# A change to a kernel

A Trainium2 kernel in Tile for eight cores. Each change is traced through the code before it is run; then its result is given, and at the end why.

## The inputs

From the reference program:

~~~python
D_MODEL = 1024
BATCH = 1
SEQ = 512
DEPTH = 1
HEAD_DIM = 64
RWKV_HEADS = 8
RWKV_WIDTH = RWKV_HEADS * HEAD_DIM
ATT_Q_HEADS = 8
ATT_KV_HEADS = 2
ATT_GROUP = ATT_Q_HEADS // ATT_KV_HEADS
ATT_WIDTH = ATT_Q_HEADS * HEAD_DIM
KV_WIDTH = ATT_KV_HEADS * HEAD_DIM
WINDOW = 128
BLOCK = 128
DECAY_LORA = 32
ICLR_LORA = 32
GATE_LORA = 96
D_FF = 2816
N_BRANCH = 2
RMS_EPS = 1e-6
GN_EPS = 64e-5
RWKV_COLS = 3 * RWKV_WIDTH + DECAY_LORA + ICLR_LORA + GATE_LORA
ATT_COLS = ATT_WIDTH + 2 * KV_WIDTH
GATE_COLS = N_BRANCH * D_MODEL
IN_COLS = RWKV_COLS + ATT_COLS + GATE_COLS
kernel_name = "rwkv7_swa_sink_macaron_hybrid"
_first_inputs = setup_float32
_narrow_inputs = setup_float32
~~~

The reference program's inputs, by name, type and shape, before any split over the cores:

~~~text
x: bfloat16 [1, 512, 1024]
ffn1_norm: bfloat16 [1, 1024]
ffn1_w_gate: bfloat16 [1, 1024, 2816]
ffn1_w_up: bfloat16 [1, 1024, 2816]
ffn1_w_down: bfloat16 [1, 2816, 1024]
mix_norm: bfloat16 [1, 1024]
w_in: bfloat16 [1, 1024, 4512]
rwkv_mu: bfloat16 [1, 1696]
rwkv_w0: bfloat16 [1, 512]
rwkv_w_lora_up: bfloat16 [1, 32, 512]
rwkv_a0: bfloat16 [1, 512]
rwkv_a_lora_up: bfloat16 [1, 32, 512]
rwkv_g_lora_up: bfloat16 [1, 96, 512]
rwkv_k_k: bfloat16 [1, 512]
rwkv_k_a: bfloat16 [1, 512]
rwkv_r_k: bfloat16 [1, 8, 64]
rwkv_ln_w: bfloat16 [1, 512]
rwkv_ln_b: bfloat16 [1, 512]
attn_q_norm: bfloat16 [1, 64]
attn_k_norm: bfloat16 [1, 64]
attn_sinks: bfloat16 [1, 8]
w_branch_rwkv: bfloat16 [1, 512, 1024]
w_branch_attn: bfloat16 [1, 512, 1024]
w_out: bfloat16 [1, 1024, 1024]
ffn2_norm: bfloat16 [1, 1024]
ffn2_w_gate: bfloat16 [1, 1024, 2816]
ffn2_w_up: bfloat16 [1, 1024, 2816]
ffn2_w_down: bfloat16 [1, 2816, 1024]
final_norm: bfloat16 [1, 1024]
~~~

## The kernel

This version passes the check below. Parts that the changes do not touch are left out, as marked.

~~~python
import contextlib
from concourse import mybir, bass
RG = [list(range(8))]
BF = mybir.dt.bfloat16
F32 = mybir.dt.float32
U16 = mybir.dt.uint16
ACT = mybir.ActivationFunctionType
OP = mybir.AluOpType
AX = mybir.AxisListType
EXP_SET = "exp_and_others"
D, T, FF, NW = 1024, 512, 352, 800
MT = [(0, 128), (128, 128), (256, 96)]
def input_shard_spec():
    s = ("core_a", "core_b", "hbm")
    spec = {}
    for f in ("ffn1", "ffn2"):
        spec[f + "_w_gate"] = (None, None, s)
        spec[f + "_w_up"] = (None, None, s)
        spec[f + "_w_down"] = (None, s, None)
    for n in ("rwkv_w0", "rwkv_a0", "rwkv_k_k", "rwkv_k_a", "rwkv_ln_w", "rwkv_ln_b", "attn_sinks"):
        spec[n] = (None, s)
    spec["rwkv_r_k"] = (None, s, None)
# ... lines 23 to 25 left out
def kernel(tc, ins, outs):
# ... lines 27 to 29 left out
    V, G = nc.vector, nc.gpsimd
    with tc.sbuf_pool(name="sb", bufs=1) as sb, tc.sbuf_pool(name="tmp", bufs=2) as tp, tc.psum_pool(
        name="psb", bufs=6
    ) as ppb, tc.psum_pool(name="psa", bufs=2) as ppa:
        def bank(name, dt=F32, tag="b"):
            pool = ppb if tag == "b" else ppa
            return pool.tile([128, 512] if dt == F32 else [128, 1024], dt, name=name, tag=tag)
        def late(inst, after):
            tc.add_manual_dep(
                inst.ins, after.ins.name,
                mybir.DependencyInfo(mybir.DependencyClass.Sync, mybir.DependencyReason.DATA), reason="late",
            )
        def const_mask(name, shape, dt, steps):
            t = sb.tile(shape, dt, name=name)
            G.memset(t[:], 1.0)
            for pat, cop, base, cm in steps:
                G.affine_select(
                    out=t[:], in_=t[:], pattern=pat, compare_op=cop, fill=0.0, base=base, channel_multiplier=cm
                )
            return t
        ident = const_mask("ident", [128, 128], BF, [([[-1, 128]], OP.is_equal, 0, 1)])
        ones = sb.tile([128, 128], BF, name="ones")
        V.memset(ones[:], 1.0)
        onew = sb.tile([128, 512], BF, name="onew", tag="f2a")
        V.memset(onew[:], 1.0)
        onef = sb.tile([128, 128], F32, name="onef")
        V.memset(onef[:], 1.0)
        dcol = sb.tile([128, 1], BF, name="dcol")
        V.memset(dcol[:], 1.0 / D)
        avg = sb.tile([128, 1], F32, name="avg")
        V.memset(avg[:], 1.0 / 128)
        mhalf = sb.tile([128, 8], F32, name="mhalf")
        V.memset(mhalf[:], -0.5)
        identf = sb.tile([128, 128], F32, name="identf")
# ... lines 64 to 66 left out
        xt = [sb.tile([128, D], BF, name=f"x{i}", tag=f"x{i}") for i in range(4)]
# ... lines 68 to 70 left out
        def load_ffn(f, after=None):
            ds = []
            for nm in ("gate", "up"):
                t = sb.tile([128, 8, FF], BF, name=f"{f}{nm}", tag=f"w{nm}")
# ... lines 75 to 78 left out
            t = sb.tile([128, 3, D], BF, name=f"{f}down", tag="wdown")
            ds.append(nc.sync.dma_start(t[:, 0:2, :], ins[f"{f}_w_down"][0, 0:256, :].rearrange("(k p) d -> p k d", p=128)))
            ds.append(nc.sync.dma_start(t[0:96, 2, :], ins[f"{f}_w_down"][0, 256:352, :]))
            w[f + "down"] = t
            if after is not None:
                for d in ds:
                    late(d, after)
        rows = sb.tile([32, 128], BF, name="rows")
# ... lines 87 to 95 left out
        xo = sb.tile([64, D], BF, name="xo")
        nc.sync.dma_start(xo[:], ins["x"][0, bass.ds(pid * 64, 64), :])
        win = sb.tile([128, 8, NW], BF, name="win")
        wsrc = ins["w_in"][0].rearrange("(k p) c -> p k c", p=128)
        nc.sync.dma_start(win[:, :, 192:352], wsrc[:, :, 1536:1696])
        for j in range(3):
            nc.sync.dma_start(win[:, :, j * 64 : j * 64 + 64], wsrc[:, :, bass.ds(pid * 64 + j * 512, 64)])
        brow = sb.tile([1, 768], BF, name="brow")
        for j in range(3):
# ... lines 105 to 113 left out
        wza = sb.tile([65, 128], BF, name="wza")
# ... lines 115 to 119 left out
        wgl = sb.tile([96, 64], BF, name="wgl")
        nc.sync.dma_start(wgl[:], ins["rwkv_g_lora_up"][0])
        nc.sync.dma_start(win[:, :, 352:416], wsrc[:, :, bass.ds(pid * 64 + 1696, 64)])
        kvh = nc.sync.snap(pid // 4)
        nc.sync.dma_start(win[:, :, 416:480], wsrc[:, :, bass.ds(kvh * 64 + 2208, 64)])
        nc.sync.dma_start(win[:, :, 480:544], wsrc[:, :, bass.ds(kvh * 64 + 2336, 64)])
        for j in range(2):
            nc.sync.dma_start(
                win[:, :, 544 + j * 128 : 672 + j * 128], wsrc[:, :, bass.ds(pid * 128 + 2464 + j * 1024, 128)]
            )
        frow = sb.tile([1, D], BF, name="frow")
# ... lines 131 to 137 left out
        amask = sb.tile([128, 2, 256], BF, name="amask")
# ... lines 139 to 143 left out
        sel = sb.tile([128, 4, 64], BF, name="sel")
        G.memset(sel[:], 0.0)
        vb, qvb = (sb.tile([128, 4, 128], BF, name=n) for n in ("vb", "qvb"))
        gl = sb.tile([128, 4, 128], F32, name="gl")
        yg = sb.tile([128, 4, 128], BF, name="yg")
# ... lines 149 to 151 left out
        for n in ("LakT", "AT0", "A0", "MrbT", "MrkT"):
            pw_out[n] = sb.tile([128, 4, 128], BF, name=n)
            G.memset(pw_out[n][:], 0.0)
        def bc(ap, n=4):
            return ap.unsqueeze(1).to_broadcast([ap.shape[0], n, ap.shape[1]])
        E_ = mybir.EngineType
        order = tc.manual_schedule(engines={E_.PE, E_.Activation, E_.DVE, E_.Pool})
        order.__enter__()
        selb = sb.tile([128, 16], F32, name="selb")
# ... lines 161 to 163 left out
        pairm = sb.tile([128, 2, 64], F32, name="pairm")
        for h in range(2):
            V.tensor_tensor(pairm[:, h, :], identf[:, 0:64], identf[:, 64:128], OP.add)
        def warm(src, n):
            wu = bank("wu", tag="a")
            for _ in range(n):
                n_ = src.shape[-1]
                mm(wu[:, 0:n_], lhsT=ident[:], rhs=src, start=True, stop=True, skip_group_check=True)
# ... lines 172 to 174 left out
        cols = sb.tile([128, 32], F32, name="cols")
# ... lines 176 to 179 left out
        ss1 = sb.tile([128, 4], F32, name="ss1")
        xps = [bank(f"xps{k}", BF) for k in range(4)]
        for i in range(4):
            junk = tp.tile([128, D], BF, name="junk", tag="j2")
# ... lines 184 to 190 left out
        rs1 = sb.tile([128, 4], F32, name="rs1")
        V.tensor_scalar(ss1[:], ss1[:], 1.0 / D, 1e-6, OP.mult, OP.add)
        G.tensor_tensor(rs1[:], ss1[:], mhalf[:, 0:4], OP.pow)
        xn = [sb.tile([128, 4, T], BF, name=f"xn{h}", tag=f"xe{h}") for h in range(2)]
        for k in range(8):
            src = xps[k // 2][:, (k % 2) * 512 : (k % 2) * 512 + 512]
            if k % 2 == 1:
                act(xn[k // 4][:, k % 4, :], src, ACT.Copy, scale=cols[:, k : k + 1])
            else:
                V.tensor_scalar(xn[k // 4][:, k % 4, :], src, cols[:, k : k + 1], None, OP.mult)
        rb1 = sb.tile([128, T], F32, name="rb1")
        def make_rb1():
            dg1 = sb.tile([128, 4, 128], F32, name="dg1", tag="f2a")
            prb = bank("prb", tag="a")
            for i in range(4):
                V.tensor_scalar(dg1[:, i, :], identf[:], rs1[:, i : i + 1], None, OP.mult)
                mm(prb[:, i * 128 : i * 128 + 128], lhsT=onef[:], rhs=dg1[:, i, :], start=(i == 0), stop=(i == 3))
            act(rb1[:], prb[:], ACT.Copy)
        hs_last = [None]
        def ffn(f, rhs, rb, recv, cc, first=None, khalf=False, after_silu=None):
            ps_, hs, sgs = {}, [], []
            for mi in range(3):
                ps_["gate", mi] = bank(f"pgate{mi}")
            for ks in (range(4), range(4, 8)) if khalf else ():
                for mi, (m0, mn) in enumerate(MT):
                    for k in ks:
                        mm(
                            ps_["gate", mi][0:mn, :], lhsT=w[f + "gate"][:, k, m0 : m0 + mn], rhs=rhs(k),
                            start=(k == 0), stop=(k == 7),
                        )
            for nm in ("gate", "up"):
                for mi, (m0, mn) in enumerate(MT):
# ... lines 223 to 225 left out
                    if nm == "up" or not khalf:
                        for k in range(8):
                            mm(p[0:mn, :], lhsT=w[f + nm][:, k, m0 : m0 + mn], rhs=rhs(k), start=(k == 0), stop=(k == 7))
                    if first is not None:
                        first()
                        first = None
                    if nm == "gate":
                        tg = sb.tile([128, T], F32, name="tg", tag=f"ft{mi}")
# ... lines 234 to 236 left out
                        sgs.append(tg)
                        if mi == 2 and after_silu is not None:
                            after_silu()
                    else:
                        h = sb.tile([128, T], BF, name=f"ffh{mi}")
                        V.tensor_tensor(
                            h[0:mn, :].rearrange("p (i s q) -> p s i q", i=4, s=8),
                            sgs[mi][0:mn, :].rearrange("p (s i q) -> p s i q", i=4, s=8),
                            p[0:mn, :].rearrange("p (s i q) -> p s i q", i=4, s=8), OP.mult,
                        )
                        hs.append(h)
                        hs_last[0] = hs[0]
            for q in range(4):
                part = sb.tile([128, 4, 256], BF, name=f"part{q}")
                pds_ = [bank("pd") for a in range(2)]
                def down(a, mis):
                    for ii in range(2):
                        i = 2 * a + ii
                        for mi in mis:
                            m0, mn = MT[mi]
                            mm(
                                pds_[a][:, ii * 256 : ii * 256 + 256], lhsT=hs[mi][0:mn, i * 128 : i * 128 + 128],
                                rhs=w[f + "down"][0:mn, mi, q * 256 : q * 256 + 256],
                                start=(mi == 0 and ii == 0), stop=True, skip_group_check=True,
                            )
                def evac(a):
                    dst = part[:, 2 * a : 2 * a + 2, :].rearrange("p i d -> p (i d)")
                    if a == 0:
                        V.tensor_copy(dst, pds_[a][:])
                    else:
                        act(dst, pds_[a][:], ACT.Copy)
                if q == 0:
                    for mis in ((0, 1), (2,)):
                        for a in range(2):
                            down(a, mis)
                    evac(0)
                    evac(1)
                else:
                    for a in range(2):
                        down(a, range(3))
                        evac(a)
                inc = cc.remote_dma_broadcast_einops(
                    recv[q][:].rearrange("p i d -> p (i d)"), part[:].rearrange("p i d -> p (i d)"),
                    remote_sem=cc.sems[q], rearrange="R (S q) F -> S (R q) F",
                )
                cc.wait_inc(cc.sems[q], inc, acquire=[recv[q][:]])
        def new_recv(n):
            return [sb.tile([128, 4, 256], BF, name=f"recv{n}{q}", tag=f"recv{q}") for q in range(4)]
        def new_every(n):
            return (
                [sb.tile([128, T, 4], BF, name=f"ev{n}{h}", tag=f"ev{h}" if n == 1 else f"xe{h}") for h in range(2)],
                sb.tile([128, 8, 64], F32, name=f"rbn{n}"),
            )
        recv = new_recv(1)
        ev1, rbm = new_every(1)
        c1s = contextlib.ExitStack()
        c1 = c1s.enter_context(
            tc.collective(replica_groups=RG, shared_outs=[t[:] for t in (*recv, *ev1, rbm)], sems=7)
        )
        ffn("ffn1", lambda k: xn[k // 4][:, k % 4, :], rb1, recv, c1, make_rb1, after_silu=lambda: nc.scalar.preload_act_table_set(EXP_SET))
        rt_ps2 = bank("rt_ps2", BF, "a")
        nc.tensor.transpose(rt_ps2[:, 0:32], rows[:], ident[0:32, 0:32])
        V.tensor_copy(cols[:, 8:32], rt_ps2[:, 8:32])
        icol = sb.tile([128, 2], F32, name="icol")
        V.tensor_scalar(icol[:], cols[:, 24:26], -1.0, 1.0, OP.mult, OP.add)
        ps1 = [bank(f"ps1{h}") for h in range(2)]
        for k in range(8):
            mm(
                ps1[k // 4][:, k % 4 * 64 : k % 4 * 64 + 64], lhsT=xo[:, k * 128 : k * 128 + 128], rhs=ident[0:64, 0:64],
                start=(k % 4 == 0), stop=True, skip_group_check=True,
            )
        hb_last = [None]
        def send_half(cc, s0, ps, half, gcol, ev, sq):
            pv = ps[half][:, 0:256].rearrange("p (k t) -> p k t", k=4)
            hb = sb.tile([128, 64, 4], BF, name=f"hb{half}")
            V.tensor_tensor(
                hb[:].rearrange("p t k -> p k t"), pv,
                cols[:, gcol + half * 4 : gcol + half * 4 + 4].unsqueeze(2).to_broadcast([128, 4, 64]), OP.mult,
            )
            inc = cc.remote_dma_broadcast_einops(
                ev[half][:].rearrange("p (r t) k -> p r (t k)", r=8), hb[:].rearrange("p t k -> p (t k)"),
                remote_sem=cc.sems[s0 + half], repeat="R p f -> S p R f",
            )
            cc.wait_inc(cc.sems[s0 + half], inc, acquire=[ev[half][:]])
            hb_last[0] = hb
            act(sq[:, half * 4 : half * 4 + 4, :], pv, ACT.Square)
        def send_rstd(cc, s0, sq, rb, mid, pre=None):
            pm = bank("pm", tag="a")
            for k in range(8):
                mm(pm[0:64, 0:1], lhsT=sq[:, k, :], rhs=dcol[:], start=(k == 0), stop=(k == 7))
            if pre is not None:
                pre()
            rs = sb.tile([64, 1], F32, name="rs")
            V.tensor_scalar(rs[:], pm[0:64, 0:1], 1e-6, None, OP.add)
            G.tensor_tensor(rs[:], rs[:], mhalf[0:64, 0:1], OP.pow)
            dg = sb.tile([64, 64], F32, name="dg")
            V.tensor_scalar(dg[:], identf[0:64, 0:64], rs[:], None, OP.mult)
            pr_ = bank("prb2", tag="a")
            mm(pr_[:, 0:64], lhsT=onef[0:64, :], rhs=dg[:], start=True, stop=True)
            mid()
            rl = sb.tile([128, 64], F32, name="rl")
            V.tensor_copy(rl[:], pr_[:, 0:64])
            inc = cc.remote_dma_broadcast_einops(
                rb[:], rl[:], remote_sem=cc.sems[s0 + 2], repeat="R p f -> S p R f"
            )
            cc.wait_inc(cc.sems[s0 + 2], inc, acquire=[rb[:]])
        pb1 = bank("pb1", tag="b")
        mm(pb1[:], lhsT=ones[0:1, :], rhs=brow[:, 0:512], start=True, stop=True)
        bcv = sb.tile([128, 512], BF, name="bcv")
        act(bcv[:], pb1[:], ACT.Copy)
        pb2 = bank("pb2", tag="b")
        mm(pb2[:, 0:129], lhsT=ones[0:1, :], rhs=brow[:, 512:641], start=True, stop=True)
        bcl = sb.tile([128, 129], F32, name="bcl")
        act(bcl[:], pb2[:, 0:129], ACT.Copy)
        MU, KK, KA, RK, QN, KN = (bcv[:, a:b] for a, b in ((0, 192), (192, 256), (256, 320), (320, 384), (384, 448), (448, 512)))
        fnb = sb.tile([128, 512], BF, name="fnb")
        pb3 = bank("pb3", tag="b")
        for hh in range(2):
            mm(
                pb3[hh * 64 : hh * 64 + 64, :], lhsT=ones[0:1, 0:64], rhs=frow[:, hh * 512 : hh * 512 + 512],
                start=True, stop=True,
            )
        act(fnb[:], pb3[:], ACT.Copy)
        x1f = sb.tile([128, 512], F32, name="x1f")
        sq1 = sb.tile([128, 8, 64], BF, name="sq", tag="sq")
        def sum_shard(q):
            for e in range(2):
                o = ps1[q // 2][:, (2 * q + e) % 4 * 64 : (2 * q + e) % 4 * 64 + 64]
                for i in range(4):
                    mm(o, lhsT=recv[q][:, i, e * 128 : e * 128 + 128], rhs=sel[:, i, :], start=False, stop=True, skip_group_check=True)
        def htok(k, i):
            return ev1[k // 4][:, i * 128 : i * 128 + 128, k % 4]
        def hall(k):
            return ev1[k // 4][:, :, k % 4]
        def t4(name, dt=BF):
            return sb.tile([128, 4, 64], dt, name=name)
        def b4(ap):
            return ap.unsqueeze(2).to_broadcast([128, 4, 64])
        def flat(t):
            return t[:].rearrange("p a b -> p (a b)")
        def gate_mm(p, j, ks):
            for k in ks:
                mm(p[:], lhsT=win[:, k, 544 + j * 128 : 672 + j * 128], rhs=hall(k), start=(k == 0), stop=(k == 7))
        def pl1_mm(ks):
            for k in ks:
                mm(pl1[0:64, :], lhsT=win[:, k, 192:256], rhs=hall(k), start=(k == 0), stop=(k == 7))
        def prk_mm(j, ks):
            for ii in range(2):
                for k in ks:
                    mm(
                        prk[j][:, ii * 192 : ii * 192 + 192], lhsT=htok(k, 2 * j + ii), rhs=win[:, k, 0:192],
                        start=(k == 0 and ii == 0), stop=True, skip_group_check=True,
                    )
        shp1 = sb.tile([64, T + 1], F32, name="shp1")
        lt = sb.tile([65, T], BF, name="lt")
        G.memset(lt[64:65, :], 1.0)
        G.memset(shp1[:, 0:1], 0.0)
        sum_shard(0)
        sum_shard(1)
        send_half(c1, 4, ps1, 0, 8, ev1, sq1)
        sum_shard(2)
        sum_shard(3)
        send_half(c1, 4, ps1, 1, 8, ev1, sq1)
        warm(win[:, 0, 0:512], 4)
        pl1 = bank("pl1")
        prk = [bank(f"prk{j}") for j in range(2)]
        def first_half():
            pl1_mm(range(2, 4))
        def before():
            warm(win[:, 0, 0:512], 3)
            pl1_mm(range(2))
        send_rstd(c1, 4, sq1, rbm, first_half, before)
        c1s.close()
        snk8 = sb.tile([128, 1], F32, name="snk8")
        V.tensor_scalar(snk8[:], bcl[:, 128:129], 8.0, None, OP.mult)
        qkn = sb.tile([64, 1], F32, name="qkn")
        V.tensor_tensor(qkn[:], cols[0:64, 26:27], cols[0:64, 27:28], OP.mult)
        for h in range(2):
            act(x1f[:, h * 256 : h * 256 + 256], ps1[h][:, 0:256], ACT.Copy)
        gsrc = sb.tile([128, 2, 8, 64], BF, name="gsrc", tag="frow")
        gall = [sb.tile([128, 8, 64], BF, name=f"gall{j}") for j in range(2)]
        yAll = sb.tile([128, 8, 64], BF, name="yAll")
        yRll = sb.tile([128, 8, 64], BF, name="yRll")
        ev2, rb2 = new_every(2)
        ycc = contextlib.ExitStack()
        cy = ycc.enter_context(
            tc.collective(
                replica_groups=RG, shared_outs=[gall[0][:], gall[1][:], yAll[:], yRll[:], ev2[0][:], ev2[1][:], rb2[:]], sems=7
            )
        )
        def a2a(n, dst, src):
            inc = cy.remote_dma_broadcast_einops(dst, src, remote_sem=cy.sems[n], rearrange="R P S F -> S P R F")
            cy.wait_inc(cy.sems[n], inc, acquire=[dst])
        rbf = rbm[:].rearrange("p r t -> p (r t)")
        rt = sb.tile([128, 4], F32, name="rt")
        sho1 = sb.tile([64, T], F32, name="sho1", tag="x0")
        pm_ = sb.tile([128, 4, 192], BF, name="pmu", tag="brow")
        rkv = sb.tile([128, 4, 192], F32, name="rkv")
        def prk_src(i):
            return prk[i // 2][:, (i % 2) * 192 : (i % 2) * 192 + 192]
        pl1_mm(range(4, 8))
        prk_mm(0, range(8))
        prt = bank("prt", tag="a")
        for i in range(4):
            mm(prt[:, i : i + 1], lhsT=rbf[:, i * 128 : i * 128 + 128], rhs=avg[:], start=(i == 0), stop=(i == 3))
        prk_mm(1, range(8))
        V.tensor_tensor(shp1[:, 1 : T + 1], pl1[0:64, :], rbf[0:64, :], OP.mult)
        act(sho1[:], shp1[:, 0:T], ACT.Copy, scale=cols[0:64, 24:25])
        gate_inst = V.tensor_copy(rt[:], prt[:, 0:4])
        rtq = sb.tile([128, 4], F32, name="rtq")
        V.scalar_tensor_tensor(sho1[:], shp1[:, 1 : T + 1], icol[0:64, 0:1], sho1[:], OP.mult, OP.add)
        act(lt[0:32, :], sho1[0:32, :], ACT.Tanh)
        V.tensor_copy(lt[32:64, :], sho1[32:64, :])
        for i in range(4):
            V.scalar_tensor_tensor(pm_[:, i, :], prk_src(i), rt[:, i : i + 1], MU, OP.mult, OP.mult)
        pqk = [None, None]
        def qk_mm(j, iis=(0, 1)):
            if 0 in iis:
                pqk[j] = bank(f"pqk{j}", tag="a")
            for ii in iis:
                for k in range(8):
                    mm(
                        pqk[j][:, ii * 192 : ii * 192 + 192], lhsT=htok(k, 2 * j + ii), rhs=win[:, k, 352:544],
                        start=(k == 0), stop=(k == 7),
                    )
        shp2 = sb.tile([96, T + 1], F32, name="shp2")
        sho2 = sb.tile([96, T], F32, name="sho2", tag="x2")
        G.memset(shp2[:, 0:1], 0.0)
        pza = bank("pza")
        for i in range(4):
            mm(pza[:, i * 128 : i * 128 + 128], lhsT=lt[:, i * 128 : i * 128 + 128], rhs=wza[:], start=(i == 0), stop=(i == 3))
        pds = []
        for j in range(2):
            pd_ = bank("pds")
            pds.append(pd_)
            mm(pd_[:, 0:384], lhsT=dsh[:], rhs=pm_[:, 2 * j : 2 * j + 2, :].rearrange("p a b -> p (a b)"), start=True, stop=False)
            if j == 0:
                mm(pd_[:, 192:384], lhsT=esh[:], rhs=pm_[:, 0, :], start=False, stop=True)
            else:
                mm(pd_[:, 0:384], lhsT=esh[:], rhs=pm_[:, 1:3, :].rearrange("p a b -> p (a b)"), start=False, stop=True)
        th = sb.tile([128, 4, 128], F32, name="th", tag="f2a")
        act(flat(th), pza[:], ACT.Tanh, scale=0.5)
        for i in range(4):
            act(rkv[:, i, :], prk_src(i), ACT.Copy, scale=rt[:, i : i + 1])
        lw = t4("lw")
        CW = -0.5 * 0.6065306597126334
        V.tensor_scalar(lw[:], th[:, :, 0:64], 1.0, CW, OP.add, OP.mult)
        aa = t4("aa", F32)
        V.tensor_scalar(aa[:], th[:, :, 64:128], 1.0, 0.5, OP.add, OP.mult)
        lwf = flat(lw)
        pc1 = bank("pc1")
        mm(pc1[:, 0:256], lhsT=up_s[:], rhs=lwf, start=True, stop=True)
        mm(pc1[:, 256:512], lhsT=up_i[:], rhs=lwf, start=True, stop=True)
        pc2 = bank("pc2")
        mm(pc2[:, 0:256], lhsT=lo_s[:], rhs=lwf, start=True, stop=True)
        mm(pc2[0:64, 256:512], lhsT=ones[:, 0:64], rhs=lwf, start=True, stop=True)
        pl2 = bank("pl2", tag="a")
        for k in range(8):
            mm(pl2[0:96, :], lhsT=win[:, k, 256:352], rhs=hall(k), start=(k == 0), stop=(k == 7))
        qk_mm(0)
        for j in range(2):
            V.tensor_tensor(
                rkv[:, 2 * j : 2 * j + 2, :], rkv[:, 2 * j : 2 * j + 2, :], pds[j][:, 0:384].rearrange("p (a b) -> p a b", a=2), OP.add
            )
        r_, k_, v_ = rkv[:, :, 0:64], rkv[:, :, 64:128], rkv[:, :, 128:192]
        kkr = t4("kkr", F32)
        V.tensor_tensor(kkr[:], k_, bc(KK), OP.mult)
        E2 = sb.tile([128, 2, 4, 64], BF, name="E2")
        act(E2[:].rearrange("p c a b -> p (c a b)"), pc1[:], ACT.Exp)
        kq = t4("kq", F32)
        act(kq[:], kkr[:], ACT.Square)
        En = t4("En")
        act(flat(En), pc1[:, 256:512], ACT.Exp, scale=-1.0)
        act(shp2[:, 1 : T + 1], pl2[0:96, :], ACT.Copy)
        Ex, Ei = E2[:, 0, :, :], E2[:, 1, :, :]
        kss = sb.tile([128, 4], F32, name="kss")
        ta = t4("ta", F32)
        G.tensor_scalar(ta[:], aa[:], -1.0, None, OP.add)
        G.tensor_tensor(ta[:], ta[:], bc(KA), OP.mult)
        V.tensor_reduce(kss[:], kq[:], AX.X, OP.add)
        V.tensor_scalar(kss[:], kss[:], 1e-24, None, OP.max)
        kin = sb.tile([128, 4], F32, name="kin")
        TR1 = sb.tile([128, 4, 128], BF, name="TR1")
        TR2 = sb.tile([128, 4, 192], BF, name="TR2")
        G.tensor_tensor(TR1[:, :, 64:128], r_, Ei, OP.mult)
        G.tensor_tensor(kin[:], kss[:], mhalf[:, 0:4], OP.pow)
        G.tensor_tensor(shp2[:, 1 : T + 1], shp2[:, 1 : T + 1], rbf[0:96, :], OP.mult)
        qkv = sb.tile([128, 4, 192], F32, name="qkv")
        qsq = sb.tile([128, 4, 128], F32, name="qsq", tag="part2")
        qf = sb.tile([128, 4, 2], F32, name="qf")
        def qk_raw(j):
            act(qsq[:, 2 * j : 2 * j + 2, :], pqk[j][:, 0:384].rearrange("p (a b) -> p a b", a=2)[:, :, 0:128], ACT.Square)
            act(qkv[:, 2 * j : 2 * j + 2, :].rearrange("p a b -> p (a b)"), pqk[j][:, 0:384], ACT.Copy)
        Er = t4("Er")
        act(flat(Er), pc2[:, 0:256], ACT.Exp)
        Pc = sb.tile([64, 2, 64], F32, name="Pc")
        act(flat(Pc), pc2[0:64, 320:448], ACT.Exp)
        k2 = t4("k2", F32)
        V.scalar_tensor_tensor(k2[:], ta[:], 1.0, k_, OP.add, OP.mult)
        e1 = t4("e1", F32)
        bbr = t4("bbr", F32)
        e2 = t4("e2", F32)
        V.scalar_tensor_tensor(e1[:], kkr[:], -1.0, Ex, OP.mult, OP.mult)
        V.tensor_tensor(bbr[:], kkr[:], aa[:], OP.mult)
        V.tensor_tensor(e2[:], bbr[:], En[:], OP.mult)
        V.tensor_tensor(TR2[:, :, 64:128], k2[:], En[:], OP.mult)
        V.tensor_tensor(TR1[:, :, 0:64], e1[:], b4(kin[:]), OP.mult)
        V.tensor_tensor(TR2[:, :, 0:64], e2[:], b4(kin[:]), OP.mult)
        act(sho2[:], shp2[:, 0:T], ACT.Copy, scale=cols[0:96, 25:26])
        act(TR2[:, :, 128:192], TR2[:, :, 0:64], ACT.Copy)
        Kh, Bh = t4("Kh"), t4("Bh")
        dP = sb.tile([64, 2, 64], F32, name="dP")
        rkk = t4("rkk", F32)
        G.tensor_tensor(Kh[:], k2[:], Er[:], OP.mult)
        G.tensor_tensor(rkk[:], r_, k2[:], OP.mult)
        G.tensor_tensor(rkk[:], rkk[:], bc(RK), OP.mult)
        G.tensor_tensor(Bh[:], bbr[:], Er[:], OP.mult)
        G.tensor_tensor(Bh[:], Bh[:], b4(kin[:]), OP.mult)
        G.tensor_tensor(dP[:], Pc[:], bc(ident[0:64, 0:64], 2), OP.mult)
        V.scalar_tensor_tensor(rtq[:], rt[:], 1.0 / 64, rt[:], OP.mult, OP.mult)
        vm = sb.tile([128, 4], F32, name="vm")
        V.tensor_reduce(vm[:], v_, AX.X, OP.add)
        V.tensor_scalar(vm[:], vm[:], 1.0 / 64, None, OP.mult)
        vc = t4("vc")
        V.tensor_tensor(vc[:], v_, b4(vm[:]), OP.subtract)
        pts = [bank(f"pt{j}", BF) for j in range(3)]
        Ts = [
            sb.tile([128, 4, 128], BF, name=f"T{j}", **({"tag": "x1"} if j == 0 else {})) for j in range(3)
# ... lines 565 to 576 left out
        bon = sb.tile([128, 4], F32, name="bon")
# ... lines 578 to 580 left out
        def pair_mm(lhs, rhs, sl):
            p = bank("pw")
            for i in range(4):
                mm(p[:, i * 128 : i * 128 + 128], lhsT=lhs[sl, i, :], rhs=rhs[sl, i, :], start=True, stop=True)
            return p
        def pair_mask(p, mask, name):
            o = pw_out[name]
            V.copy_predicated(o[:], bc(mask[:].bitcast(U16)), p[:].rearrange("p (a b) -> p a b", a=4))
            return o
# ... lines 590 to 593 left out
        AT = pair_mask(pAT, up_s, "AT0")
        A = pair_mask(pA0, lo_s, "A0")
# ... lines 596 to 600 left out
        gths = [sb.tile([128, T], F32, name=f"gth{j}", tag=f"ft{j}") for j in range(2)]
        X = sb.tile([128, 4, 128], BF, name="X")
# ... lines 603 to 608 left out
        def cp(eng, o, i):
            if eng == "a":
                act(o, i, ACT.Copy)
            else:
                V.tensor_copy(o, i)
        qkT = sb.tile([64, 2, T], BF, name="qkT", tag="x3")
        pqt = [None, None]
        def qk_transpose(c, src):
            pqt[c] = bank("pqt", BF, "a")
            for i in range(4):
                nc.tensor.transpose(pqt[c][0:64, i * 128 : i * 128 + 128], src[:, i, :], ident[:])
        def qk_evac(c):
            if c == 0:
                act(qkT[:, 0, :], pqt[0][0:64, 0:512], ACT.Copy, scale=qkn[:])
            else:
                act(qkT[:, 1, :], pqt[1][0:64, 0:512], ACT.Copy)
        pscs = [None, None]
        def scores(j, iis=(0, 1)):
            if 0 in iis:
                pscs[j] = bank("psc", tag="a")
            psc = pscs[j]
            for ii in iis:
                i = 2 * j + ii
                mm(psc[:, ii * 256 : ii * 256 + 256], lhsT=ident[:], rhs=amask[:, int(i == 0), :], start=(ii == 0), stop=True, skip_group_check=True)
                c0 = 128 if i == 0 else 0
                mm(
                    psc[:, ii * 256 + c0 : ii * 256 + 256], lhsT=qkT[:, 0, i * 128 : i * 128 + 128],
                    rhs=qkT[:, 1, i * 128 - 128 + c0 : i * 128 + 128], start=False, stop=True, skip_group_check=True,
                )
        mx = sb.tile([128, 4], F32, name="mx")
        nmx = sb.tile([128, 4], F32, name="nmx")
        pr = sb.tile([128, 4, 256], BF, name="pr", tag="xo")
        den = sb.tile([128, 4], F32, name="den")
        esk = sb.tile([128, 4], F32, name="esk")
        def row_max(j, iis=(0, 1)):
            for ii in iis:
                i = 2 * j + ii
                V.tensor_reduce(mx[:, i : i + 1], pscs[j][:, ii * 256 : ii * 256 + 256], AX.X, OP.max)
            if 1 in iis:
                js = slice(2 * j, 2 * j + 2)
                V.tensor_scalar(nmx[:, js], mx[:, js], snk8[:], -0.125, OP.max, OP.mult)
        def exps(j, iis=(0, 1)):
            for i in (2 * j + ii for ii in iis):
                act(pr[:, i, :], pscs[j][:, i % 2 * 256 : i % 2 * 256 + 256], ACT.Exp, bias=nmx[:, i : i + 1], scale=0.125, accum_out=den[:, i : i + 1])
        def probs():
            act(esk[:], nmx[:], ACT.Exp, bias=bcl[:, 128:129])
            V.tensor_tensor(den[:], den[:], esk[:], OP.add)
            V.reciprocal(den[:], den[:])
        prT = sb.tile([128, 4, 2, 128], BF, name="prT", tag="recv1")
        yA = sb.tile([128, 8, 64], BF, name="yA")
# ... lines 659 to 684 left out
        def qk_norm():
            rt2 = rt[:].unsqueeze(2).to_broadcast([128, 4, 2])
            V.tensor_reduce(qf[:], qsq[:].rearrange("p a (c b) -> p a c b", c=2), AX.X, OP.add)
            V.tensor_tensor(qf[:], qf[:], rtq[:].unsqueeze(2).to_broadcast([128, 4, 2]), OP.mult)
            V.tensor_scalar(qf[:], qf[:], 1e-6, None, OP.add)
            qff = qf[:].rearrange("p a c -> p (a c)")
            G.tensor_tensor(qff, qff, mhalf[:, 0:8], OP.pow)
        def qk_scale():
            rt2 = rt[:].unsqueeze(2).to_broadcast([128, 4, 2])
            V.tensor_tensor(qf[:], qf[:], rt2, OP.mult)
            G.tensor_tensor(kb[:], qkv[:, :, 64:128], qf[:, :, 1:2].to_broadcast([128, 4, 64]), OP.mult)
            G.tensor_tensor(qraw[:], qkv[:, :, 0:64], qf[:, :, 0:1].to_broadcast([128, 4, 64]), OP.mult)
            G.tensor_tensor(vb[:, :, bass.ds(gpar * 64, 64)], qkv[:, :, 128:192], b4(rt[:]), OP.mult)
        yR = sb.tile([128, 8, 64], BF, name="yR")
        sgb = sb.tile([96, T], BF, name="sgb")
        gt, qv = t4("gt", F32), t4("qv", F32)
        for lev in range(7):
            cur, xbs, nx = [(t_[1], t_[2], t_[3]) for t_ in st], [], []
            for s in range(2):
                _, ATs, As = cur[s]
                na = None
                if lev < 6:
                    na = bank("na")
                    for ii in range(2):
                        mm(na[:, ii * 128 : ii * 128 + 128], lhsT=As[:, ii, :], rhs=ATs[:, ii, :], start=True, stop=True)
                if lev < 5:
                    for ii in range(2):
                        mm(na[:, 256 + ii * 128 : 384 + ii * 128], lhsT=ATs[:, ii, :], rhs=As[:, ii, :], start=True, stop=True)
                nx.append(na)
            if lev == 0:
                for s in range(2):
                    for ii in range(2):
                        i = 2 * s + ii
                        mm(st[s][1][:, ii, 64:128], lhsT=LakT[:, i, :], rhs=vc[:, i, :], start=False, stop=True, skip_group_check=True)
            for s in range(2):
                xb = tp.tile([128, 2, 128], BF, name="xb", tag=f"xb{s}")
                xbs.append(xb)
                if lev < 6:
                    nxt = tp.tile([128, 4, 128], BF, name="nxt", tag=f"nxt{s}")
                    st[s][2], st[s][3] = nxt[:, 0:2, :], nxt[:, 2:4, :]
                    w_ = 512 if lev < 5 else 256
                    if s == 0:
                        cp("a", flat(nxt)[:, 0:w_], nx[s][:, 0:w_])
                cp("va"[s] if lev in (1, 2, 3) else "av"[s] if lev == 6 else "v", flat(xb), st[s][0][:, 0:256])
                if lev < 6 and s == 1:
                    cp("a", flat(nxt)[:, 0:w_], nx[s][:, 0:w_])
# ... lines 731 to 751 left out
            for s in range(2):
                pxv, ATs, _ = cur[s]
                for ii in range(2):
                    mm(pxv[:, ii, :], lhsT=ATs[:, ii, :], rhs=xbs[s][:, ii, :], start=False, stop=True, skip_group_check=True)
            if lev == 0:
                qk_norm()
# ... lines 758 to 781 left out
        W = lambda i: X[:, i, 0:64]
        Z = lambda i: X[:, i, 64:128]
        pG = bank("pG")
        GT = sb.tile([64, 2, 64], F32, name="GT")
# ... lines 786 to 790 left out
        S = sb.tile([64, 3, 64], F32, name="S")
        Sb = sb.tile([64, 3, 64], BF, name="Sb")
        def state(c):
            o = pH[0:64, c * 64 : c * 64 + 64]
            mm(o, lhsT=GT[:, c - 1, :], rhs=S[:, c - 1, :], start=False, stop=True, skip_group_check=True)
            if c < 2:
                V.tensor_copy(S[:, c, :], o)
                V.tensor_copy(Sb[:, c, :], S[:, c, :])
            else:
                V.tensor_copy(Sb[:, c, :], o)
        V.tensor_copy(S[:, 0, :], pH[0:64, 0:64])
# ... lines 802 to 804 left out
        pYs, yrs = [], sb.tile([128, 4], F32, name="yrs")
        ysq, yss = t4("ysq", F32), sb.tile([128, 4], F32, name="yss")
        def y_bank(i):
            return pYs[max(i - 1, 0)][:, (i == 1) * 64 : (i == 1) * 64 + 64]
        def y_start(i):
            if i != 1:
                pYs.append(bank("pY"))
            y = y_bank(i)
            mm(y, lhsT=MrkT[:, i, :], rhs=vc[:, i, :], start=(i != 1), stop=True, skip_group_check=True)
            mm(y, lhsT=MrbT[:, i, :], rhs=Z(i), start=False, stop=True, skip_group_check=True)
        def y_state(i):
            mm(y_bank(i), lhsT=QT[:, i, :], rhs=Sb[:, i - 1, :], start=False, stop=True, skip_group_check=True)
        def y_sq(i):
            act(ysq[:, i, :], y_bank(i), ACT.Square, accum_out=yss[:, i : i + 1])
        def y_pow(a, b):
            V.tensor_scalar(yss[:, a:b], yss[:, a:b], 1.0 / 64, 64e-5, OP.mult, OP.add)
            G.tensor_tensor(yrs[:, a:b], yss[:, a:b], mhalf[:, a:b], OP.pow)
        def y_gain(i):
            o = yg[:, i, :].rearrange("p (e c) -> p e c", e=2)
            V.tensor_tensor(o, bc(y_bank(i), 2), gl[:, i, :].rearrange("p (e c) -> p e c", e=2), OP.mult)
        def send_gate(j):
            act(gsrc[:, j], gths[j][:].rearrange("p (s t) -> p s t", s=8), ACT.Tanh, scale=0.5)
            a2a(j and 3, gall[j][:], gsrc[:, j])
        QT = sb.tile([64, 4, 128], BF, name="QT")
# ... lines 829 to 847 left out
        y_sq(3)
        exps(0, (0,))
        y_pow(0, 3)
        y_pow(3, 4)
        exps(0, (1,))
        gate_mm(pgt[1], 1, range(1, 4))
        exps(1)
        for i in range(4):
            y_gain(i)
        pyt = [bank(f"pyt{h}") for h in range(2)]
        dgy = sb.tile([128, 4, 128], BF, name="dgy")
        for i in range(4):
            V.tensor_scalar(dgy[:, i, :], ident[:], yrs[:, i : i + 1], None, OP.mult)
            o = pyt[i // 2][:, i % 2 * 128 : i % 2 * 128 + 128]
            mm(o, lhsT=qvb[:, i, :], rhs=ident[:], start=(i % 2 == 0), stop=True, skip_group_check=True)
        for i in range(4):
            o = pyt[i // 2][:, i % 2 * 128 : i % 2 * 128 + 128]
            mm(o, lhsT=yg[:, i, :], rhs=dgy[:, i, :], start=False, stop=True, skip_group_check=True)
        probs()
        yRf = yR[:].rearrange("p a b -> p (a b)")
        act(yRf[:, 0:256], pyt[0][:, 0:256], ACT.Copy, scale=0.5)
        act(yRf[:, 256:512], pyt[1][:, 0:256], ACT.Copy, scale=0.5)
        for i in range(4):
            V.tensor_scalar(pr[:, i, :], pr[:, i, :], den[:, i : i + 1], None, OP.mult)
        a2a(2, yRll[:], yR[:])
        gate_mm(pgt[1], 1, range(4, 8))
        V.tensor_tensor(gths[1][:], pgt[1][:], rbf, OP.mult)
        attend()
        a2a(1, yAll[:], yA[:])
        wb = [sb.tile([128, 4, D], BF, name=f"wb{j}") for j in range(2)]
        for j, n in enumerate(("w_branch_rwkv", "w_branch_attn")):
            late(nc.sync.dma_start(wb[j][:], ins[n][0].rearrange("(j p) d -> p j d", p=128)), gate_inst)
        wo = sb.tile([128, 8, D], BF, name="wo")
        late(nc.sync.dma_start(wo[:], ins["w_out"][0].rearrange("(k p) d -> p k d", p=128)), gate_inst)
        load_ffn("ffn2", gate_inst)
        pA = [bank(f"pA{h}", tag="a") for h in range(2)]
        pR = bank("pR")
        yps = [sb.tile([128, 4, 64], BF, name=f"yp{j}") for j in range(2)]
        def pair_sum(j, y):
            v = y[:].rearrange("p (j e) t -> p j e t", e=2)
            V.tensor_tensor(yps[j][:], v[:, :, 0, :], v[:, :, 1, :], OP.add)
        def branch(p, j, dts, d0=0):
            for dt in dts:
                for r in range(4):
                    mm(
                        p[:, (dt - d0) * 64 : (dt - d0) * 64 + 64], lhsT=wb[j][:, r, dt * 128 : dt * 128 + 128], rhs=yps[j][:, r, :],
                        start=(dt == d0 and r == 0), stop=True, skip_group_check=True,
                    )
        def gated(p, j, half, name, c0=None):
            c0 = half * 256 if c0 is None else c0
            m = sb.tile([128, 4, 64], BF, name=f"{name}{half}")
            V.scalar_tensor_tensor(
                m[:], gall[j][:, half * 4 : half * 4 + 4, :], 1.0,
                p[:, c0 : c0 + 256].rearrange("p (k t) -> p k t", k=4), OP.add, OP.mult,
            )
            return m
        def proj_out(ms, ks, dts):
            for k in ks:
                for dt in dts:
                    mm(
                        ps2[dt // 4][:, dt % 4 * 64 : dt % 4 * 64 + 64], lhsT=wo[:, k, dt * 128 : dt * 128 + 128], rhs=ms[k // 4][:, k % 4, :],
                        start=False, stop=True, skip_group_check=True,
                    )
        pair_sum(0, yRll)
        branch(pR, 0, range(8))
        ps2 = [bank(f"ps2{h}") for h in range(2)]
        for h in range(2):
            mm(ps2[h][:, 0:256], lhsT=identf[:], rhs=x1f[:, h * 256 : h * 256 + 256], start=True, stop=True, skip_group_check=True)
        mR = [gated(pR, 0, h, "mR") for h in range(2)]
        pair_sum(1, yAll)
        mA = []
        for h in range(2):
            branch(pA[h], 1, range(4 * h, 4 * h + 4), 4 * h)
            m = gated(pA[h], 1, h, "mA", 0)
            V.tensor_tensor(m[:], m[:], mR[h][:], OP.add)
            mA.append(m)
        proj_out(mA, range(4), range(8))
        x2f = sb.tile([128, 512], F32, name="x2f", tag="x1f")
        sq2 = sb.tile([128, 8, 64], BF, name="sq2", tag="sq")
        for half in range(2):
            proj_out(mA, range(4, 8), range(4 * half, 4 * half + 4))
            send_half(cy, 4, ps2, half, 16, ev2, sq2)
        for h in range(2):
            act(x2f[:, h * 256 : h * 256 + 256], ps2[h][:, 0:256], ACT.Copy)
        x3 = []
        def residual():
            x3.extend(bank(f"x3{c}", tag="a") for c in range(2))
            for c in range(2):
                for h in range(2):
                    for j in range(2):
                        dt = 4 * h + 2 * c + j
                        mm(
                            x3[c][h * 64 : h * 64 + 64, j * 128 : j * 128 + 128], lhsT=x2f[:, dt * 64 : dt * 64 + 64], rhs=identf[:],
                            start=(j == 0), stop=True, skip_group_check=True,
                        )
        warm(win[:, 0, 0:512], 6)
        send_rstd(cy, 4, sq2, rb2, residual)
        ycc.close()
        recv2 = new_recv(2)
        oall = [sb.tile([128, 8, 256], BF, name=f"oall{h}", tag=f"ev{h}") for h in range(2)]
        c2s = contextlib.ExitStack()
        c2 = c2s.enter_context(tc.collective(replica_groups=RG, shared_outs=[t[:] for t in (*recv2, *oall)], sems=6))
        ffn("ffn2", lambda k: ev2[k // 4][:, :, k % 4], rb2[:].rearrange("p r t -> p (r t)"), recv2, c2, khalf=True)
        fss = sb.tile([128, 2], F32, name="fss")
        for q in (0, 1, 2, 3):
            hp = q // 2 * 64
            for i in range(4):
                mm(
                    x3[q % 2][hp : hp + 64, 0:256], lhsT=sel[:, i, :], rhs=recv2[q][:, i, :],
                    start=False, stop=True, skip_group_check=True,
                )
            if q >= 2:
                fj = tp.tile([128, 256], F32, name="fj", tag="j2")
                act(fj[:], x3[q % 2][:, 0:256], ACT.Square, accum_out=fss[:, q - 2 : q - 1])
        pf = bank("pf")
        for c in range(2):
            mm(pf[:, 0:1], lhsT=pairm[:].rearrange("p a b -> p (a b)"), rhs=fss[:, c : c + 1], start=(c == 0), stop=(c == 1))
        fr = sb.tile([128, 1], F32, name="fr")
        V.tensor_scalar(fr[:], pf[:, 0:1], 1.0 / D, 1e-6, OP.mult, OP.add)
        G.tensor_tensor(fr[:], fr[:], mhalf[:, 0:1], OP.pow)
        ob = sb.tile([128, 512], BF, name="ob")
        odst = outs[0][0].rearrange("(r p) (h c x) -> h c p r x", p=64, h=2, c=2)
        for c in range(2):
            cs = slice(c * 256, c * 256 + 256)
            V.scalar_tensor_tensor(ob[:, cs], x3[c][:, 0:256], fr[:], fnb[:, cs], OP.mult, OP.mult)
            inc = c2.remote_dma_broadcast_einops(oall[c][:], ob[:, cs], remote_sem=c2.sems[4 + c], repeat="R p f -> S p R f")
            c2.wait_inc(c2.sems[4 + c], inc, acquire=[oall[c][:]])
        c2s.close()
        for c in range(2):
            for h in range(2):
                (nc.sync if h else nc.scalar).dma_start(odst[h, c], oall[c][h * 64 : h * 64 + 64])
        order.__exit__(None, None, None)
~~~

## The check

Each version is built for the chip and then run in the instruction-level simulator with its race detector on. The run must end, and the outputs must be finite and agree with the reference within bounds. A version can fail by a data race, a semaphore race, a deadlock, NaN or inf, wrong values, a read of memory that it has not written, or a refusal by the build. The simulator fills memory that was never written with NaN and refuses most reads of bytes that still belong to an earlier tile. Tile gives a tile its slot at its first write; tiles of one tag take their slots in the order in which the code first writes them, while other ready work may be reordered; a deadlock over slots is found when the kernel is built.

## Change 1, to the kernel above

~~~diff
--- before.py
+++ after.py
@@ -380,8 +380,8 @@
         def pl1_mm(ks):
             for k in ks:
                 mm(pl1[0:64, :], lhsT=win[:, k, 192:256], rhs=hall(k), start=(k == 0), stop=(k == 7))
-        def prk_mm(j, ks):
-            for ii in range(2):
+        def prk_mm(j, ks, iis=(0, 1)):
+            for ii in iis:
                 for k in ks:
                     mm(
                         prk[j][:, ii * 192 : ii * 192 + 192], lhsT=htok(k, 2 * j + ii), rhs=win[:, k, 0:192],
@@ -439,16 +439,14 @@
         prt = bank("prt", tag="a")
         for i in range(4):
             mm(prt[:, i : i + 1], lhsT=rbf[:, i * 128 : i * 128 + 128], rhs=avg[:], start=(i == 0), stop=(i == 3))
-        prk_mm(1, range(8))
+        prk_mm(1, range(8), (0,))
         V.tensor_tensor(shp1[:, 1 : T + 1], pl1[0:64, :], rbf[0:64, :], OP.mult)
         act(sho1[:], shp1[:, 0:T], ACT.Copy, scale=cols[0:64, 24:25])
-        gate_inst = V.tensor_copy(rt[:], prt[:, 0:4])
-        rtq = sb.tile([128, 4], F32, name="rtq")
         V.scalar_tensor_tensor(sho1[:], shp1[:, 1 : T + 1], icol[0:64, 0:1], sho1[:], OP.mult, OP.add)
         act(lt[0:32, :], sho1[0:32, :], ACT.Tanh)
         V.tensor_copy(lt[32:64, :], sho1[32:64, :])
-        for i in range(4):
-            V.scalar_tensor_tensor(pm_[:, i, :], prk_src(i), rt[:, i : i + 1], MU, OP.mult, OP.mult)
+        gate_inst = V.tensor_copy(rt[:], prt[:, 0:4])
+        rtq = sb.tile([128, 4], F32, name="rtq")
         pqk = [None, None]
         def qk_mm(j, iis=(0, 1)):
             if 0 in iis:
@@ -465,6 +463,9 @@
         pza = bank("pza")
         for i in range(4):
             mm(pza[:, i * 128 : i * 128 + 128], lhsT=lt[:, i * 128 : i * 128 + 128], rhs=wza[:], start=(i == 0), stop=(i == 3))
+        prk_mm(1, range(8), (1,))
+        for i in range(4):
+            V.scalar_tensor_tensor(pm_[:, i, :], prk_src(i), rt[:, i : i + 1], MU, OP.mult, OP.mult)
         pds = []
         for j in range(2):
             pd_ = bank("pds")
@@ -940,8 +941,8 @@
                             x3[c][h * 64 : h * 64 + 64, j * 128 : j * 128 + 128], lhsT=x2f[:, dt * 64 : dt * 64 + 64], rhs=identf[:],
                             start=(j == 0), stop=True, skip_group_check=True,
                         )
-        warm(win[:, 0, 0:512], 6)
-        send_rstd(cy, 4, sq2, rb2, residual)
+        warm(win[:, 0, 0:512], 4)
+        send_rstd(cy, 4, sq2, rb2, lambda: None, residual)
         ycc.close()
         recv2 = new_recv(2)
         oall = [sb.tile([128, 8, 256], BF, name=f"oall{h}", tag=f"ev{h}") for h in range(2)]
~~~

### Trace

1. The diff, in order.
 - Hunk 1: `prk_mm` gains `iis=(0, 1)`. It touches the banks `prk[0]` and `prk[1]` (tag "b").
 - Hunk 2: `prk_mm(1, range(8))` becomes the `(0,)` half. `gate_inst` and `rtq` move below the two writes of `lt`, and the `pm_` loop leaves this place.
 - Hunk 3: `prk_mm(1, range(8), (1,))` and the `pm_` loop now follow the `pza` matmuls.
 - Hunk 4: `warm(..., 6)` becomes 4. `send_rstd(cy, 4, sq2, rb2, residual)` becomes `(…, lambda: None, residual)`, so `residual` runs as `pre` rather than `mid`. It touches `pm`, `prb2`, `x3[0]` and `x3[1]`, all tag "a".

2. Does splitting the `prk[1]` group damage its accumulation? The flag is `start=(k == 0 and ii == 0)`. The `(0,)` call has k=0 start on columns 0:192, then k=1..7 adding. The `(1,)` call writes columns 192:384 with start false from k=0. By the Trainium skill's PSUM page, the first start cleared the written-bits of the whole 2 KiB bank in all four quadrants, so k=0 at ii=1 overwrites and k=1..7 add. Between the halves PE writes only `pza`, another bank. The sums are the same as with one call. `prk_mm(0, range(8))` takes the default and runs both halves.

3. Do readers of `prk` see finished data? `prk_src(2)` and `prk_src(3)` read `prk[1]` in the moved `pm_` loop, traced after `prk_mm(1, range(8), (1,))`. Tile's dependencies are per bank, so VectorE waits for the last matmul there, and no PE write to that bank comes later. The `rkv` reads on ScalarE also come later. No collision arises.

4. Is `rt` read before its moved write? The instructions now ahead of it read `shp1`, `icol`, `sho1`; none uses `rt`. The first user is the `pm_` loop, after hunk 3. `gate_inst` is assigned before every `late(..., gate_inst)`, and `rtq` before its write. `pm_` is complete before the `pds` matmuls read it.

5. Could PE stall at `pza` on something behind it? `pza` needs `lt`, which needs `shp1`, hence `pl1` and `rbf`, all before it. Tag "b" has six slots: `pl1`, `prk0`, `prk1`, `pza` and two `pds` fill six, and the `ps1` pair's last read, the `x1f` copy, is earlier. `prt` (tag "a") is released by `gate_inst`, which needs no PE work behind `pza`. No cycle here.

6. Hunk 4: who holds the tag "a" slots? The pool is `psum_pool(name="psa", bufs=2)`. Inside `send_rstd` the code now writes:
 - `pm = bank("pm", tag="a")`, eight matmuls: first slot.
 - `pre()`, which is `residual`: `x3.extend(bank(f"x3{c}", tag="a") for c in range(2))`, then four matmuls into `x3[0]` and four into `x3[1]`.
 - `pr_ = bank("prb2", tag="a")`, then `mm(pr_[:, 0:64], ...)`.
 The earlier `wu`, `pA[0]` and `pA[1]` have no accesses left at this point.

7. By hand: `pm` takes slot 0 and `x3[0]` slot 1. `x3[1]` waits for `pm` to be released. Its reader is `V.tensor_scalar(rs[:], pm[0:64, 0:1], ...)`, which needs only the `pm` matmuls, so slot 0 frees and `x3[1]` takes it. Next `prb2` needs a slot, and both belong to `x3`.

8. When does either `x3` tile end? After `ffn("ffn2", ...)` come `mm(x3[q % 2][hp : hp + 64, 0:256], ... start=False)`, then the `ACT.Square` reads and `V.scalar_tensor_tensor(ob[:, cs], x3[c][:, 0:256], ...)`. On PE, whose order is fixed by `tc.manual_schedule`, those matmuls stand behind the `prb2` matmul. The data also closes the loop: `prb2` feeds `rl`, which feeds `rb2`, used by `ffn2`, whose output reaches `x3` through `recv2`.

9. Could `prb2` be written before `x3`? Tiles of one tag are first written in code order, and that order is `pm`, `x3[0]`, `x3[1]`, `prb2`. In the old placement `prb2` came ahead of `x3`: `x3[0]` followed `pm`, and `x3[1]` followed `prb2` once `rl` had read it, a read that needs nothing from `x3`. That escape is gone.

10. The shorter `warm` only removes two scratch matmuls and orders nothing. Hunks 1 to 3 hold as far as the printed lines go. The fault to expect is the slot cycle: `prb2` waits for `x3`, whose last uses wait for `prb2`. It holds on every schedule and should be found when the kernel is built, before any value is computed.

Verdict before the run: it deadlocks (chance of passing: 3 in 100).

### Result

The version deadlocked.

~~~text
concourse.bass_interp.DeadlockException: Deadlock detected!
Tile prb2_1424 (needed by I-1425, InstMatmult from kernel.py::335) is waiting for a slot of tag 'a' of pool 'psa' (bufs=2); all of that tag's slots are held by x30_1409, x31_1410.
If the tiles on a line above must be live at the same time, raise bufs= for their tag or give some of them another tag.
Core 0, ins I-1427, InstTensorCopy from kernel.py::338 deadlocked waiting for instruction I-1425, InstMatmult from kernel.py::335 to complete in instruction I-1427
Core 0, ins I-1428, InstRemoteDMABroadcastHostgenTriggerAnt from kernel.py::339 deadlocked waiting for instruction I-1427, InstTensorCopy from kernel.py::338 to complete in instruction I-1428
Core 0, ins I-1429, InstRemoteWaitInc from kernel.py::342 deadlocked waiting for instruction I-1428, InstRemoteDMABroadcastHostgenTriggerAnt from kernel.py::339 to complete in instruction I-1429
Core 0, ins I-1436, InstRemoteDMABroadcastHostgenTriggerAnt from kernel.py::950 deadlocked waiting for instruction I-1429, InstRemoteWaitInc from kernel.py::342 to start in instruction I-1436
Core 0, ins I-1437, InstRegisterAlu from kernel.py::950 deadlocked waiting for instruction I-1436, InstRemoteDMABroadcastHostgenTriggerAnt from kernel.py::950 to start in instruction I-1437
Core 0, ins I-1441, InstMatmult from kernel.py::217 deadlocked waiting for instruction I-1425, InstMatmult from kernel.py::335 to start in instruction I-1441
Core 0, ins I-1442, InstMatmult from kernel.py::217 deadlocked waiting for instruction I-1441, InstMatmult from kernel.py::217 to start in instruction I-1442
Core 0, ins I-1443, InstMatmult from kernel.py::217 deadlocked waiting for instruction I-1442, InstMatmult from kernel.py::217 to start in instruction I-1443
Core 0, ins I-1445, InstMatmult fro
~~~

## Trying a fix

Steps 7 to 9 found this. prb2_1424, needed by I-1425 at line 335, waits on tag 'a' (bufs=2), held by x30_1409 and x31_1410. A repair must give `prb2` a slot outside that tag; tag "b" has room at both calls, while moving `x3` there would occupy two banks through `ffn2`.

~~~diff
--- before.py
+++ after.py
@@ -332,5 +332,5 @@
             dg = sb.tile([64, 64], F32, name="dg")
             V.tensor_scalar(dg[:], identf[0:64, 0:64], rs[:], None, OP.mult)
-            pr_ = bank("prb2", tag="a")
+            pr_ = bank("prb2", tag="b")
             mm(pr_[:, 0:64], lhsT=onef[0:64, :], rhs=dg[:], start=True, stop=True)
             mid()
~~~

`prb2` no longer waits for `x3`, and `rl` frees its bank. The new risk is pressure on the six slots of tag "b". At the first call the `ps1` pair, `pl1`, `prb2` and the `prk` pair make six; `pza` can follow once `rl` or `x1f` is copied. At the second, the `ps2` pair, `prb2` and three gate banks make six, with earlier reads done. A left-out line could hold another bank, but that is unlikely. Chance of passing: 90 in 100.

The patched version passed the check.

The patched version passed, so the tag move cures the slot cycle; it was not run on a chip. `residual` stays in `pre`, and nothing of the change is given up. The one edit also moves `prb2` to tag "b" in the first call, where no cycle existed. The forecast's word on left-out lines was a guess. Its "must" was too strong: passing `residual` as `mid` again would also break the cycle, though it would take back that part of hunk 4. Raising `bufs` to 3, as the message offers, would need a ninth PSUM bank unless the `psb` pool gave one up, since the two pools already ask for six and two. Hunks 1 to 3 passed only together with the rest.

## Why change 1 failed

The deciding rule is Tile's stated one: tiles of one tag take their slots at first write, in code order, and a slot comes free only when its tile has no access left. With `bufs=2`, a tile may follow two others only if one of them can end without it.

Before the change `prb2` came ahead of `x3`, and its reader `rl` needs nothing from `x3`, so its slot came free.

On a chip. The build stops while the instructions are being ordered, so no program exists and nothing reaches a chip.

The trace in hindsight. Steps 6 to 9 decided it, and they hold: two slots, four tiles in the order `pm`, `x3[0]`, `x3[1]`, `prb2`, of which only `pm` is released without `prb2`.

Step 8's data path leans on `ffn`'s use of `rb`, which lies in lines left out (the printed `mm` lines read `ev2` through `rhs(k)`). The PE order closes the loop without it, and the message lists an `ffn` matmul behind the waiting one. The patched version differs from the failing one only in the `prb2` tag, so its pass shows that the `prk` split, the moved `gate_inst` and the shorter `warm`, taken together, pass the check. Step 5's count of tag "b" leaves room for it: in the first call `prb2` is done once `rl` is copied, and `pza` and the `pds` pair come later.

To carry over. When a tile's first write is moved ahead of that of another tile of the same tag, list that tag's first writes in code order against `bufs`. For each tile left waiting, ask whether at least one holder can reach its last access, read or write, without that tile, counting both data and the fixed order of each engine.
